# A change to a kernel

A Trainium2 kernel in raw Bass for eight cores. Each change is traced through the code before it is run; then its result is given, and at the end why.

## The inputs

From the reference program:

~~~python
D_MODEL = 2048
BATCH = 8
SEQ = 2048
DEPTH = 1
N_META = 16
POOL_WIDTH = D_MODEL // 2
POOL_WINDOWS = (2, 4, 8, 16)
N_POOL_GROUPS = len(POOL_WINDOWS)
POOL_GROUP_DIM = POOL_WIDTH // N_POOL_GROUPS
CONV_WIDTH = D_MODEL // 2
CONV_KERNEL = 31
D_FF = 4 * D_MODEL
IN_COLS = POOL_WIDTH + 2 * CONV_WIDTH + 2 * D_MODEL
RMS_EPS = 1e-6
LN_EPS = 1e-5
def setup_inputs(seed: int = 0) -> dict:
    key = jax.random.key(seed)
    ks = jax.random.split(key, 24)
    f32 = jnp.float32
    n = lambda k, shape, s: jax.random.normal(k, shape, f32) * s
    gain = lambda k, shape: 1.0 + 0.05 * jax.random.normal(k, shape, f32)
    return {
        "x": jax.random.normal(ks[0], (BATCH, SEQ, D_MODEL), f32),
        "meta": n(ks[1], (N_META, D_MODEL), 1.0),
        "g_pre_mix": gain(ks[2], (DEPTH, D_MODEL)),
        "w_in": n(ks[3], (DEPTH, D_MODEL, IN_COLS), D_MODEL ** -0.5),
        "w_pool_grp": n(ks[4], (DEPTH, N_POOL_GROUPS, POOL_GROUP_DIM, POOL_GROUP_DIM), POOL_GROUP_DIM ** -0.5),
        "pool_scale": gain(ks[5], (DEPTH, POOL_WIDTH)),
        "w_pool_out": n(ks[6], (DEPTH, POOL_WIDTH, D_MODEL), POOL_WIDTH ** -0.5),
        "w_dw": n(ks[7], (DEPTH, CONV_KERNEL, CONV_WIDTH), CONV_KERNEL ** -0.5),
        "b_dw": n(ks[8], (DEPTH, CONV_WIDTH), 0.02),
        "conv_ln_g": gain(ks[9], (DEPTH, CONV_WIDTH)),
        "conv_ln_b": n(ks[10], (DEPTH, CONV_WIDTH), 0.02),
        "w_conv_out": n(ks[11], (DEPTH, CONV_WIDTH, D_MODEL), CONV_WIDTH ** -0.5),
        "w_o": n(ks[12], (DEPTH, D_MODEL, D_MODEL), D_MODEL ** -0.5),
        "g_post_mix": gain(ks[13], (DEPTH, D_MODEL)),
        "g_pre_mlp": gain(ks[14], (DEPTH, D_MODEL)),
        "w_up": n(ks[15], (DEPTH, D_MODEL, D_FF), D_MODEL ** -0.5),
        "w_down": n(ks[16], (DEPTH, D_FF, D_MODEL), D_FF ** -0.5),
        "g_post_mlp": gain(ks[17], (DEPTH, D_MODEL)),
    }
~~~

## The kernel

This version passes the check below. Parts that the changes do not touch are left out, as marked.

~~~python
import contextlib
import itertools
import numpy as np
import concourse.bass as bass
import concourse.mybir as mybir
# ... lines 6 to 11 stand in the diff
D = 2048
SEQ = 2048
NMETA = 16
CW = 1024
KCONV = 31
TP = 1024
NPASS = SEQ // TP
RMS_EPS = 1e-6
# ... lines 20 to 23 left out
class Counts:
    def __init__(self):
        self.now = {}
        self.value = {}
        self.strict = False
    def restart(self, strict):
        self.now = {}
        self.strict = strict
    def up(self, sem, *step):
        n = self.now.get(sem, 0) + 1
        self.now[sem] = n
        assert self.value.setdefault((sem,) + step, n) == n, (sem, step)
        return 1
    def at(self, sem, *step):
        if self.strict:
            return self.value[(sem,) + step]
        return self.value.get((sem,) + step, 1)
class Dry:
    def then_inc(self, sem, n):
        return self
    def wait_ge(self, sem, n):
        return self
    def step(self, *a, **k):
# ... lines 47 to 49 left out
def build_program():
    nc = bass.Bass("TRN2", target_bir_lowering=False, dynamic_dma_scratch_size=DMA_SCRATCH)
    def din(name, shape):
        return nc.dram_tensor(name, list(shape), F32, kind="ExternalInput").ap()
# ... lines 54 to 61 left out
    w_up_d = din("w_up", [32, 128, 4096])
    w_dn_d = din("w_dn", [32, 128, 4096])
    out_d = nc.dram_tensor("out", [16, 128, SEQ], F32, kind="ExternalOutput").ap()
    h_d = nc.dram_tensor("h_keep", [16, 128, SEQ], F32, kind="Internal").ap()
# ... lines 66 to 72 stand in the diff
    ptr = [SB_BASE]
    def room(nbytes):
        at = ptr[0]
        ptr[0] += (nbytes + 31) // 32 * 32
        return at
    cst = sb(room(344 * 4), [128, 344], F32, "cst")
    wdw = cst[:, 0:248]
    gpm, gpl, gqm, gql = (cst[:, 248 + 16 * i:264 + 16 * i] for i in range(4))
    psc, bdw, lng, lnb = (cst[:, 312 + 8 * i:320 + 8 * i] for i in range(4))
    ones_f = sb(room(512), [128, 128], F32, "ones")
    eps = sb(room(12), [128, 3], F32, "eps")
    halo_z = sb(room(480), [128, 8, 15], F32, "haloz")
    halo_a = sb(room(480), [128, 8, 30], BF16, "haloa")
    wgrp = sb(room(4096), [128, 4, 2, 256], BF16, "wgrp")
    R0 = room(4 * 8192)
    U0 = room(32768)
    F0 = room(65536)
    H0 = room(32768)
    A0 = room(8 * 1056 * 2)
    P0 = room(16384)
# ... lines 93 to 100 stand in the diff
    gsb = [sb(F0 + 32768 * h + 16384, [128, 16, 512], BF16, f"gsb{h}") for h in range(2)]
    hid = sb(H0, [128, 16, TP], BF16, "hid")
    cc = sb(H0, [128, 8, TP], F32, "cc")
    pB = [[sb(H0 + 4096 * j + 2048 * h, [128, 512], BF16, f"pB{j}_{h}") for j in range(8)] for h in range(2)]
    hsq = sb(H0, [128, 8, 512], F32, "hsq")
    vst = sb(H0 + 16384, [128, 2, TP], F32, "vst")
    sgst = sb(H0 + 24576, [128, 2, TP], F32, "sgst")
    aa = sb(A0, [128, 8, 1056], BF16, "aa")
    pA = sb(P0, [128, 8, TP], BF16, "pA")
    def piece(i, name):
        return sb(S0 + 2048 * i, [128, 512], F32, name)
    acs, acq = piece(0, "acs"), piece(1, "acq")
    csq = [piece(2 + i, f"csq{i}") for i in range(2)]
    sa = [[sb(U0 + 16384 * (1 - h) + 2048 * i, [128, 512], F32, f"sa{h}{i}") for i in range(8)] for h in range(2)]
    idle = piece(4, "idle")
    tb = [piece(6 + i, f"tb{i}") for i in range(2)]
# ... lines 117 to 122 stand in the diff
    x_r = [accY, accH]
    n_r = [r_o, piece(9, "rn1")]
    i_r = [r_o, piece(7, "ri1")]
    xsq0 = [accY, accH]
    metaT = sb(S0 + 2048, [128, 16, 16], F32, "metaT")
    msq = sb(S0 + 3072, [128, 16, 16], F32, "msq")
    vm = sb(S0, [128, 8, 16], F32, "vm")
# ... lines 130 to 143 left out
    IN_AT = {"z": 0, "v": 4, "g": 8, "ga": 12, "gb": 20}
    RAW, NEXT = FRONT[:3], FRONT[3:6]
    SUMS_AT, ROOT_AT = (15, 2), (15, 3)
    SQUARES_AT = {(3, 3): (0, 1), (8, 3): (2, 3), (12, 0): (4, 5), (15, 0): (6, 7)}
# ... lines 148 to 162 stand in the diff
        for h in range(2):
            for og in range(4):
                ahead += [(("po", s, h, og), w_half_d[og]), (("co", s, h, og), w_half_d[4 + og])]
            if h == 0:
                ahead += [(("wo", s, 0, t), w_half_d[8 + t]) for t in range(8)]
# ... lines 168 to 179 stand in the diff
            after_pool[tile_no["wo", s, 1, t]] = s
    def cols(s, h):
        return slice(s * TP + h * 512, s * TP + h * 512 + 512)
    def groups(s):
        if s + 1 < NPASS:
            return [(0, 0, 512), (1, 0, 512)]
        return [(0, 0, 512), (1, 0, 256), (1, 256, 256)]
    LAST = NPASS - 1
    T = Counts()
    BK = {}
    with contextlib.ExitStack() as es:
        def semaphore(name):
            return es.enter_context(nc.semaphore("s_" + name))
        mm_done, act_done, dve_done = semaphore("mm_done"), semaphore("act_done"), semaphore("dve_done")
        tile_in = [semaphore(f"tile{i}") for i in range(8)]
# ... lines 195 to 201 left out
        h_kept = [semaphore(f"h_kept{i}") for i in range(2)]
# ... lines 203 to 206 left out
        def bank_of(*step):
            return banks[BK.get(step, 0)]
# ... lines 209 to 212 left out
        def tensor(e):
# ... lines 214 to 222 left out
            def next_bank(step, by):
                i = ring[0] % 6
                ring[0] += 1
                return take(i, step, by)
            def arrive(name):
                i = tile_no[name]
                e.wait_ge(tile_in[slot_of[i]], 16 * slot_use[i])
                return slots[slot_of[i]]
            def leave(name):
                T.value[("mm", "tile", tile_no[name])] = T.now["mm"]
            def group(step, by, w, n, c0, nk, rhs, pace=None, cols_n=512):
                bk = next_bank(step, by)
                for k in range(nk):
                    if pace is not None:
                        pace(k)
                    inst = e.matmul(bk[:, 0:cols_n], lhsT=w[:, k * n + c0:k * n + c0 + 128], rhs=rhs(k), start=(k == 0),
                                    stop=(k == nk - 1))
                inst.then_inc(mm_done, T.up("mm", *step))
            def raw_tile(kind, h, w):
                steps = [(kind, 0, oc, h) for oc in range(2)]
                bks = [next_bank(step, "act" if h == 1 and kind != "z" else "dve") for step in steps]
                for k in range(16):
# ... lines 245 to 248 left out
                    for oc in range(2):
                        inst = e.matmul(bks[oc], lhsT=w[:, k * 256 + oc * 128:k * 256 + oc * 128 + 128], rhs=raw[:, k, :],
# ... lines 251 to 253 left out
            def meta_group(kind, j, w, c0, i):
                step = ("m" + kind, j)
                bk = take(6 + i, step, "act")
# ... lines 257 to 260 left out
            def ones_sum(step, acc, by, bk=6, n=512, c0=0):
                b = take(bk, step, by)
                e.matmul(b[:, c0:c0 + n], lhsT=ones_f, rhs=acc, start=True, stop=True).then_inc(
                    mm_done, T.up("mm", *step))
# ... lines 265 to 284 left out
            for s in range(NPASS):
# ... lines 286 to 313 left out
                def group_maps():
                    if s == 0:
                        e.wait_ge(wgrp_in, 16)
                    for g in range(4):
                        e.wait_ge(dve_done, T.at("dve", "dsb", s, 2 * g + 1))
                        for h in range(2):
                            for dj in range(2):
                                bk = next_bank(("grp", s, 2 * g + dj, h), "act")
                                for kc in range(2):
                                    inst = e.matmul(bk, lhsT=wgrp[:, g, kc, dj * 128:(dj + 1) * 128],
# ... lines 324 to 349 left out
                def convolved(h, pr):
                    w = arrive(("co", s, h, pr // 2))
                    for j in (2 * pr, 2 * pr + 1):
                        pace = None
                        if j == 0:
                            pace = lambda k: e.wait_ge(act_done, T.at("act", "pB", s, h, k))
# ... lines 356 to 358 left out
                def out_tile(h, t):
                    w = arrive(("wo", s, h, t))
                    for oc in range(2):
                        pace = None
                        if t == 0 and oc == 0:
                            pace = lambda k: e.wait_ge(dve_done, T.at("dve", "m", s, h, k))
# ... lines 365 to 383 left out
                def up_tile(q, t, halves):
                    w = arrive(("up", s, q, t))
                    for oc in range(2):
                        for h in halves:
                            pace = None
                            if q == 0 and t == 0 and oc == 0:
                                pace = lambda k: e.wait_ge(act_done, T.at("act", "u2", s, h, k))
                            group(("up", s, q, 2 * t + oc, h), "act", w, 256, oc * 128, 16, lambda k: U[:, h, k, :], pace)
                            if q == 0 and t == 0 and oc == 0 and h == 0:
                                e.wait_ge(dve_done, T.at("dve", "ay", s, 1, 15))
# ... lines 394 to 437 stand in the diff
                            e.wait_ge(dve_done, T.at("dve", "af", s, g - 1, 15))
                            ones_sum(("NF", s, g - 1), (accY, accH)[h0][:, d0:d0 + n0], "act", 6, n0)
            last = len(groups(LAST)) - 1
            h, c0, n = groups(LAST)[last]
            e.wait_ge(dve_done, T.at("dve", "af", LAST, last, 15))
            ones_sum(("NF", LAST, last), (accY, accH)[h][:, c0:c0 + n], "act", 6, n)
        def scalar(e):
            def root(step, dst, n=512, bias=eps[:, 0:1]):
                e.wait_ge(mm_done, T.at("mm", *step))
                e.activation(out=dst, in_=bank_of(*step)[:, 0:n], func=AF.Sqrt, scale=1.0 / D,
                             bias=bias).then_inc(act_done, T.up("act", *step))
            def x_square(h, k):
# ... lines 450 to 456 left out
                e.activation(out=dst, in_=F[:, h, k, :], func=AF.Square).then_inc(act_done, T.up("act", "q0", h, k))
            e.wait_ge(dve_done, T.at("dve", "consts"))
            e.wait_ge(cst_in, 16)
            def raw_u(k):
                e.activation(out=raw[:, k, :], in_=F[:, 0, k, :], func=AF.Copy, scale=gpm[:, k:k + 1]).then_inc(
# ... lines 462 to 471 left out
            e.activation(out=msq, in_=metaT, func=AF.Square).then_inc(act_done, T.up("act", "msq"))
            def in_evict(kind, s, j, h):
                e.wait_ge(mm_done, T.at("mm", kind, s, j, h))
                bk = bank_of(kind, s, j, h)
                half = slice(h * 512, (h + 1) * 512)
                if kind == "v":
                    if j >= 2:
                        e.wait_ge(dve_done, T.at("dve", "glu", s, j - 2))
                    e.activation(out=vst[:, j % 2, half], in_=bk, func=AF.Copy).then_inc(
# ... lines 481 to 505 left out
            def meta_evict(kind, j):
                e.wait_ge(mm_done, T.at("mm", "m" + kind, j))
                bk = bank_of("m" + kind, j)
# ... lines 509 to 531 left out
            def ln_silu(s, h, j):
                e.wait_ge(dve_done, T.at("dve", "lnscale", s, h, j))
                e.activation(out=pB[h][j], in_=cc[:, j, h * 512:(h + 1) * 512], func=AF.Silu, scale=lng[:, j:j + 1],
                             bias=lnb[:, j:j + 1]).then_inc(act_done, T.up("act", "pB", s, h, j))
            n_hq = 0
            for s in range(NPASS):
                def first_tap(j):
                    e.wait_ge(dve_done, T.at("dve", "ahalo", s, j if j < 4 else 7))
                    e.activation(out=cc[:, j, :], in_=aa[:, j, 0:TP], func=AF.Identity,
                                 scale=wdw[:, j * KCONV:j * KCONV + 1], bias=bdw[:, j:j + 1]).then_inc(
# ... lines 542 to 590 left out
                for kind, t in FRONT[6 if s == 0 else 0:]:
# ... lines 592 to 594 left out
                    for oc in range(2):
                        for h in range(2):
                            in_evict(kind, s, 2 * t + oc, h)
                            if gate:
                                at = (n_gate, 2 * oc + h)
                                for j in SQUARES_AT.get(at, ()):
                                    conv_square(s, 0, j)
                                if at == ROOT_AT:
                                    ln_root(s, 0)
                    if s == 0 and kind in ("v", "g", "z"):
# ... lines 605 to 611 stand in the diff
                    if (kind, t) == ("z", 3):
                        first_tap(2)
                        first_tap(3)
                    if gate and n_gate in (4, 6):
# ... lines 616 to 623 left out
                def y_evict(h, oc):
                    e.wait_ge(mm_done, T.at("mm", "y", s, h, oc))
                    if oc == 0:
                        e.wait_ge(dve_done, T.at("dve", "m", s, h, 15))
                    bk = bank_of("y", s, h, oc)
                    e.activation(out=F[:, h, oc, :], in_=bk, func=AF.Copy).then_inc(act_done, T.up("act", "yc", s, h, oc))
                    e.activation(out=bk, in_=bk, func=AF.Square).then_inc(act_done, T.up("act", "yq", s, h, oc))
                def mlp_in(h, k):
# ... lines 632 to 634 left out
                    e.activation(out=U[:, h, k, :], in_=F[:, h, k, :], func=AF.Copy, scale=gpl[:, k:k + 1]).then_inc(
                        act_done, T.up("act", "u2", s, h, k))
                def h_square(h, k, n):
                    if k == 0:
                        if h == 0:
                            e.wait_ge(mm_done, T.at("mm", "NO", s, 1))
                    elif n >= 3:
                        e.wait_ge(dve_done, T.at("dve", "hqn", s, n - 3))
                    e.activation(out=(accY, accH)[h] if k == 0 else hqs[n % 3], in_=F[:, h, k, :],
                                 func=AF.Square).then_inc(act_done, T.up("act", "hq", s, h, k))
                def relu(q, jj, h, n):
                    e.wait_ge(mm_done, T.at("mm", "up", s, q, jj, h))
                    if n >= NRS:
                        e.wait_ge(dve_done, T.at("dve", "rs", s, n - NRS))
                    e.activation(out=rs[n % NRS], in_=bank_of("up", s, q, jj, h), func=AF.Relu).then_inc(
                        act_done, T.up("act", "up", s, q, jj, h))
# ... lines 651 to 681 left out
                for i in range(16):
                    relu(0, i, 1, n)
                    n += 1
                    for c in range(2):
                        h_square(i // 8, 2 * (i % 8) + c, nq)
# ... lines 687 to 710 stand in the diff
                        for i in range(32):
                            h, k = i // 16, i % 16
                            r = rowX_no(s + 1, h, k)
                            e.wait_ge(rowX_in[r % 3], 16 * (r // 3 + 1))
                            if i > 0:
                                e.wait_ge(dve_done, T.at("dve", "a1", s + 1, (i - 1) // 16, (i - 1) % 16))
                            e.activation(out=banks[7], in_=rowX[r % 3], func=AF.Square).then_inc(
                                act_done, T.up("act", "q1", s + 1, h, k))
                for g, (h, c0, w) in enumerate(groups(s)):
                    for oc in range(16):
                        part = F[:, h, oc, c0:c0 + w]
                        e.wait_ge(dve_done, T.at("dve", "dn3", s, g, oc, "sum"))
                        e.activation(out=bank_of("dn3", s, g, oc)[:, 0:w], in_=part, func=AF.Square).then_inc(
                            act_done, T.up("act", "fq", s, g, oc))
                        if s == LAST:
                            e.activation(out=part, in_=part, func=AF.Copy, scale=gql[:, oc:oc + 1]).then_inc(
# ... lines 727 to 736 stand in the diff
            def inverse(r, *step):
                e.wait_ge(act_done, T.at("act", *step))
                e.reciprocal(out=r, in_=r).then_inc(dve_done, T.up("dve", "inv", *step))
                e.wait_ge(dve_done, T.at("dve", "inv", *step))
            e.memset(ones_f, 1.0)
            e.memset(eps[:, 0:1], RMS_EPS)
            e.memset(eps[:, 1:2], LN_EPS)
            e.memset(eps[:, 2:3], 4.0 * RMS_EPS ** 1.5)
            e.memset(halo_a, 0.0).then_inc(dve_done, T.up("dve", "consts"))
            def raw_u(k):
                e.wait_ge(x1_in[k // 4], 16)
                if k == 0:
                    e.wait_ge(mm_done, T.at("mm", "v", 0, 1, 0))
                e.tensor_scalar(out=raw[:, k, :], in0=F[:, 1, k, :], scalar1=gpm[:, k:k + 1], scalar2=None,
                                op0=ALU.mult).then_inc(dve_done, T.up("dve", "ux", 1, k))
            def x_sum(h, k):
                acc = xsq0[h]
# ... lines 754 to 757 left out
            def scaled(h, k):
                e.scalar_tensor_tensor(out=U[:, h, k, :], in0=F[:, h, k, :], scalar=gpm[:, k:k + 1], in1=i_r[h],
                                       op0=ALU.mult, op1=ALU.mult).then_inc(dve_done, T.up("dve", "u", 0, h, k))
            def raw_evict(kind, h):
                half = slice(h * 512, (h + 1) * 512)
                for j in range(2):
                    e.wait_ge(mm_done, T.at("mm", kind, 0, j, h))
# ... lines 765 to 769 left out
                    e.tensor_tensor(out=out, in0=bank_of(kind, 0, j, h), in1=i_r[h], op=ALU.mult).then_inc(
                        dve_done, T.up("dve", kind, 0, j, h))
            def raw_scaled(kind):
                held = vst if kind == "v" else sgst
                for j in range(2):
                    e.wait_ge(act_done, T.at("act", kind, 0, j, 1))
                    e.tensor_tensor(out=held[:, j, 512:1024], in0=held[:, j, 512:1024], in1=i_r[1], op=ALU.mult).then_inc(
# ... lines 777 to 827 left out
            for s in range(NPASS):
# ... lines 829 to 879 left out
                        e.wait_ge(mm_done, T.at("mm", "tile", tile_no["gb", 0, 2]))
# ... lines 881 to 972 left out
                def square_hid(q, jj, h, n):
                    e.wait_ge(act_done, T.at("act", "up", s, q, jj, h))
                    e.tensor_tensor(out=hid[:, jj, h * 512:(h + 1) * 512], in0=rs[n % NRS], in1=rs[n % NRS],
                                    op=ALU.mult).then_inc(dve_done, T.up("dve", "hid", s, q, jj, h))
                    T.value[("dve", "rs", s, n)] = T.now.get("dve", 1)
# ... lines 978 to 1009 left out
                ahead = 12
# ... lines 1011 to 1071 left out
                for i in range(16):
                    square_hid(0, i, 1, n)
                    n += 1
                    for c in range(2):
                        h, k = i // 8, 2 * (i % 8) + c
# ... lines 1077 to 1096 stand in the diff
                                    acc = x_r[hh]
                                    e.wait_ge(act_done, T.at("act", "q1", s + 1, hh, k))
                                    if k == 0:
                                        e.tensor_copy(out=acc, in_=banks[7]).then_inc(
                                            dve_done, T.up("dve", "a1", s + 1, hh, 0))
                                    else:
                                        add(acc, banks[7], acc, "a1", s + 1, hh, k)
                def f_sum(g, oc):
                    h, c0, w = groups(s)[g]
                    acc = (accY, accH)[h][:, c0:c0 + w]
# ... lines 1107 to 1113 stand in the diff
                    r = rowV_no("U", s + 1, h, k)
                    e.wait_ge(rowV_in[r % 6], 16 * (r // 6 + 1))
                    e.scalar_tensor_tensor(out=U[:, h, k, :], in0=rowV[r % 6], scalar=gpm[:, k:k + 1],
                                           in1=n_r[h], op0=ALU.mult, op1=ALU.mult).then_inc(
                        dve_done, T.up("dve", "u", s + 1, h, k))
                for g, (h, c0, w) in enumerate(groups(s)):
                    for oc in range(17):
                        if oc < 16:
                            part = F[:, h, oc, c0:c0 + w]
                            e.wait_ge(mm_done, T.at("mm", "dn3", s, g, oc))
# ... lines 1124 to 1129 left out
                        if g > 0 and oc == 2:
                            h0, d0, w0 = groups(s)[g - 1]
# ... lines 1132 to 1139 left out
            last = len(groups(LAST)) - 1
            h, c0, w = groups(LAST)[last]
# ... lines 1142 to 1144 left out
        def gpsimd(e):
            for i, src in enumerate(tiles):
# ... lines 1147 to 1150 left out
                if i == tile_no["po", 0, 0, 0]:
                    e.wait_ge(halved, 16 * len(HALVED))
                if slot_before[i] is not None:
                    e.wait_ge(mm_done, T.at("mm", "tile", slot_before[i]))
                if i in after_conv:
                    for j in (4, 5, 6, 7):
# ... lines 1157 to 1163 stand in the diff
            e.dma_start(out=cst, in_=cst_d).then_inc(cst_in, 16)
            for g in range(8):
                e.dma_start(out=F[:, 0, 2 * g:2 * g + 2, :],
                            in_=x_d[2 * g:2 * g + 2].rearrange("k p t -> p k t")[:, :, cols(0, 0)]).then_inc(x0_in[g], 16)
            e.dma_start(out=metaT.rearrange("p k t -> p (k t)"), in_=meta_d).then_inc(meta_in, 16)
            e.wait_ge(tile_in[6], 16)
# ... lines 1170 to 1172 left out
            def keep_out(s, h, g):
                e.wait_ge(dve_done, T.at("dve", "fin", s, h, 4 * g + 3))
                e.dma_start(out=out_d[4 * g:4 * g + 4].rearrange("k p t -> p k t")[:, :, cols(s, h)],
                            in_=F[:, h, 4 * g:4 * g + 4, :]).then_inc(out_kept[h], 16)
# ... lines 1177 to 1181 left out
            def row_v(kind, s, h, k):
# ... lines 1183 to 1189 left out
                src = x_d if kind == "U" else h_d
                e.dma_start(out=rowV[n % 6], in_=src[k][:, cols(s, h)]).then_inc(rowV_in[n % 6], 16)
            for s in range(NPASS):
                e.wait_ge(mm_done, T.at("mm", "yb", s, 0, 15))
# ... lines 1194 to 1197 left out
                e.wait_ge(mm_done, T.at("mm", "yb", s, 1, 15))
# ... lines 1199 to 1204 left out
                e.dma_start(out=h_d.rearrange("k p t -> p k t")[:, :, cols(s, 0)], in_=F[:, 0, :, :]).then_inc(
                    h_kept[0], 16)
                e.wait_ge(dve_done, T.at("dve", "h", s, 1, 15))
# ... lines 1208 to 1218 stand in the diff
                    for h in range(2):
                        for k in range(16):
                            row_v("H", s, h, k)
# ... lines 1222 to 1228 stand in the diff
                    rowU_in[i], 16)
            for i in range(4):
                last_rows(0, i)
            for g, (h, c0, w) in enumerate(groups(LAST)):
                for i in range(4):
                    e.wait_ge(dve_done, T.at("dve", "fin", LAST, g, i))
                    at = LAST * TP + h * 512 + c0
                    e.dma_start(out=out_d[4 * i:4 * i + 4].rearrange("k p t -> p k t")[:, :, at:at + w],
                                in_=F[:, h, 4 * i:4 * i + 4, c0:c0 + w]).then_inc(out_kept[h], 16)
                    if h == 0:
                        last_rows(1, i)
            e.wait_ge(out_kept[0], 64 * NPASS)
            e.wait_ge(out_kept[1], 64 * NPASS + 64)
# ... lines 1242 to 1259 left out
        return np.asarray(v, dtype=np.float32).reshape(n, 128).T
# ... lines 1261 to 1265 left out
        np.asarray(w_dw, dtype=np.float32)[0].T.reshape(8, 128, KCONV).transpose(1, 0, 2).reshape(128, 8 * KCONV),
        chan(np.asarray(g_pre_mix)[0], 16), chan(np.asarray(g_pre_mlp)[0], 16), chan(np.asarray(g_post_mix)[0], 16),
        chan(np.asarray(g_post_mlp)[0], 16), chan(np.asarray(pool_scale)[0], 8), chan(np.asarray(b_dw)[0], 8),
        chan(np.asarray(conv_ln_g)[0], 8), chan(np.asarray(conv_ln_b)[0], 8)], axis=1)
# ... lines 1270 to 1290 left out
~~~

## The check

Each version is built for the chip and then run in the instruction-level simulator with its race detector on. The run must end, and the outputs must be finite and agree with the reference within bounds. A version can fail by a data race, a semaphore race, a deadlock, NaN or inf, wrong values, a read of memory that it has not written, or a refusal by the build. The simulator fills memory that was never written with NaN and refuses most reads of bytes that still belong to an earlier tile.

## Change 1, to the kernel above

~~~diff
--- before.py
+++ after.py
@@ -6,6 +6,7 @@
 from concourse.bass_utils import run_bass_kernel_spmd
 F32 = mybir.dt.float32
 BF16 = mybir.dt.bfloat16
+F16 = mybir.dt.float16
 AF = mybir.ActivationFunctionType
 ALU = mybir.AluOpType
 AX = mybir.AxisListType
@@ -66,7 +67,7 @@
     w_half_d = nc.dram_tensor("w_half", [16, 128, 4096], BF16, kind="Internal").ap()
     cnt = [0]
     def sb(off, shape, dt, name):
-        nbytes = int(np.prod(shape[1:])) * (2 if dt == BF16 else 4)
+        nbytes = int(np.prod(shape[1:])) * (4 if dt == F32 else 2)
         cnt[0] += 1
         assert off + nbytes <= SB_END, (name, off, nbytes)
         return nc.alloc_sbuf_tensor_at(f"{name}_{cnt[0]}", list(shape), dt, offset=off).ap()
@@ -93,8 +94,12 @@
     S0 = room(22528)
     SLOT_AT = [R0 + 8192 * i for i in range(4)] + [A0, A0 + 8192, P0, P0 + 8192]
     slots = [sb(SLOT_AT[i], [128, 4096], BF16, f"slot{i}") for i in range(8)]
+    slots_up = [sb(SLOT_AT[i], [128, 16, 256], F16, f"slotup{i}") for i in range(4)]
     U = sb(U0, [128, 2, 16, 512], BF16, "u")
     raw = sb(A0, [128, 16, 512], BF16, "raw")
+    un = sb(U0, [128, 2, 16, 512], F16, "un")
+    sm1, sm2, sm4 = (sb(A0 + 8192 * i, [128, 8, 512], F16, f"sm{i}") for i in range(3))
+    wsum = [sb(at, [128, 3, 8, 128], F16, "wsum") for at in (A0 + 24576, S0 + 4096)]
     F = sb(F0, [128, 2, 16, 512], F32, "f")
     zx = [sb(F0 + 4160 * i, [128, 1040], F32, f"zx{i}") for i in range(4)]
     gsa = [sb(F0 + 32768 * h, [128, 16, 512], BF16, f"gsa{h}") for h in range(2)]
@@ -117,6 +122,9 @@
     pt = [sb(S0 + 8192 + 4160 * i, [128, 1040], F32, f"pt{i}") for i in range(2)]
     accY, accH, r_o = piece(8, "accY"), piece(9, "accH"), piece(10, "ro")
     e4 = [piece(i, f"e4{i}") for i in range(2)]
+    r_h = [piece(i, f"rh{i}") for i in range(2)]
+    snap = [piece(i, f"snap{i}") for i in (5, 6, 7)] + [sb(A0 + 30720, [128, 512], F32, "snapx")] + [
+        piece(i, f"snap{i}") for i in (0, 1)]
     hqs = [piece(2 + i, f"hqs{i}") for i in range(3)]
     NRS = 3
     rs = [piece(5 + i, f"rs{i}") for i in range(NRS)]
@@ -148,15 +156,17 @@
     AHEAD = 3
     tiles, tile_no, slot_of, slot_use, slot_before = [], {}, [], [], []
     users = [[] for _ in range(8)]
+    tile_to = []
     def add_tile(name, src, slot):
         i = len(tiles)
+        tile_to.append(slots_up[slot].rearrange("p k c -> p (k c)") if name[0] == "up" and name[2] > 0 else slots[slot])
         tile_no[name] = i
         tiles.append(src)
         slot_of.append(slot)
         slot_before.append(users[slot][-1] if users[slot] else None)
         users[slot].append(i)
         slot_use.append(len(users[slot]))
-    after_conv, after_pool = {}, {}
+    after_conv, after_pool, after_sums = {}, {}, {}
     HALVED = [w_po_d[i] for i in range(4)] + [w_co_d[i] for i in range(4)] + [w_o_d[i] for i in range(8)]
     for s in range(NPASS):
         ahead = [((kind, s, t), w_in_d[IN_AT[kind] + t]) for kind, t in FRONT]
@@ -168,12 +178,16 @@
         ring = itertools.cycle(range(4))
         for i, (name, src) in enumerate(ahead):
             add_tile(name, src, i + 2 if s == 0 and i in (4, 5) else next(ring))
-        back = [(("wo", s, 1, t), w_half_d[8 + t]) for t in range(8)]
+        for t in range(8):
+            add_tile(("wo", s, 1, t), w_half_d[8 + t], t)
         for q in range(4):
-            back += [(("up", s, q, t), w_up_d[q * 8 + t]) for t in range(8)]
-            back += [(("dn", s, q, t), w_dn_d[q * 8 + t]) for t in range(8)]
-        for i, (name, src) in enumerate(back):
-            add_tile(name, src, i % 8)
+            for t in range(8):
+                add_tile(("up", s, q, t), w_up_d[q * 8 + t], t if q == 0 else t % 4)
+            for t in range(8):
+                add_tile(("dn", s, q, t), w_dn_d[q * 8 + t], t if q == 3 else t % 4)
+            if q == 3:
+                for t in range(4, 8):
+                    after_sums[tile_no["dn", s, 3, t]] = s
         for t in (4, 5):
             after_conv[tile_no["wo", s, 1, t]] = s
         for t in (6, 7):
@@ -394,44 +408,81 @@
                                 ones_sum(("NO", s, 1), accY, "act")
                     if 1 in halves:
                         leave(("up", s, q, t))
-                def dn_tile(q, t, halves):
+                def dn_first(q, steps, w):
+                    at = [next_bank(step, "dve") for step, oc, h in steps]
+                    for k0, k1 in ((0, 14), (14, 16)):
+                        for bk, (step, oc, h) in zip(at, steps):
+                            for k in range(k0, k1):
+                                e.wait_ge(act_done, T.at("act", "hid", s, q, k, h))
+                                inst = e.matmul(bk, lhsT=w[:, k * 256 + oc * 128:k * 256 + oc * 128 + 128],
+                                                rhs=hid[:, k, h * 512:(h + 1) * 512], start=(k == 0), stop=(k == 15))
+                            if k1 == 16:
+                                inst.then_inc(mm_done, T.up("mm", *step))
+                def dn_tile(q, t):
                     w = arrive(("dn", s, q, t))
-                    for oc in range(2):
-                        for h in halves:
-                            pace = None
+                    if t == 0 and q > 0:
+                        dn_first(q, [(("dn", s, q, oc, h), oc, h) for oc in range(2) for h in range(2)], w)
+                    else:
+                        for oc in range(2):
+                            for h in range(2):
+                                pace = None
+                                if t == 0 and oc == 0:
+                                    pace = lambda k: e.wait_ge(dve_done, T.at("dve", "hid", s, q, k, h))
+                                group(("dn", s, q, 2 * t + oc, h), "dve", w, 256, oc * 128, 16,
+                                      lambda k: hid[:, k, h * 512:(h + 1) * 512], pace)
                             if t == 0 and oc == 0:
-                                pace = lambda k: e.wait_ge(dve_done, T.at("dve", "hid", s, q, k, h))
-                            group(("dn", s, q, 2 * t + oc, h), "act" if q == 0 else "dve", w, 256, oc * 128, 16,
-                                  lambda k: hid[:, k, h * 512:(h + 1) * 512], pace)
+                                e.wait_ge(dve_done, T.at("dve", "ah", s, 1, 15))
+                                ones_sum(("NH", s, 0), accY, "act")
+                                ones_sum(("NH", s, 1), accH, "act", 7)
                     leave(("dn", s, q, t))
+                def product(step, by, rhs, w):
+                    bk = next_bank(step, by)
+                    for k in range(8):
+                        inst = e.matmul(bk, lhsT=w(k), rhs=rhs(k), start=(k == 0), stop=(k == 7))
+                    inst.then_inc(mm_done, T.up("mm", *step))
+                def seven(q):
+                    for t in range(8):
+                        arrive(("up", s, q, t))
+                        w, ws = slots_up[t % 4], wsum[t % 2]
+                        if q == 1 and t == 0:
+                            e.wait_ge(dve_done, T.at("dve", "un", s, 1, 15))
+                        product(("p1", s, q, t), "act", lambda k: un[:, 0, k, :], lambda k: w[:, k, 0:128])
+                        product(("p2", s, q, t), "dve", lambda k: un[:, 0, 8 + k, :], lambda k: w[:, 8 + k, 0:128])
+                        e.wait_ge(dve_done, T.at("dve", "wsum1", s, q, t))
+                        product(("p6", s, q, t), "dve", lambda k: sm2[:, k, :], lambda k: ws[:, 1, k, :])
+                        e.wait_ge(dve_done, T.at("dve", "wsum2", s, q, t))
+                        product(("p7", s, q, t), "dve", lambda k: un[:, 1, k, :], lambda k: w[:, k, 128:256])
+                        product(("p5", s, q, t), "dve", lambda k: sm1[:, k, :], lambda k: ws[:, 0, k, :])
+                        product(("p3", s, q, t), "dve", lambda k: sm4[:, k, :], lambda k: w[:, 8 + k, 128:256])
+                        leave(("up", s, q, t))
+                        e.wait_ge(dve_done, T.at("dve", "wsum3", s, q, t))
+                        product(("p4", s, q, t), "dve", lambda k: un[:, 1, 8 + k, :], lambda k: ws[:, 2, k, :])
+                        if q == 2 and t == 0 and s + 1 < NPASS:
+                            e.wait_ge(dve_done, T.at("dve", "a1", s + 1, 1, 15))
+                            ones_sum(("N1", s + 1, 0), accY, "act")
+                            ones_sum(("N1", s + 1, 1), accH, "act")
                 for q in range(4):
                     if q == 0:
                         for h in range(2):
                             for t in range(8):
                                 up_tile(0, t, (h,))
                     else:
-                        for t in range(8):
-                            up_tile(q, t, (0, 1))
-                            if q == 1 and t == 0:
-                                e.wait_ge(dve_done, T.at("dve", "ah", s, 1, 15))
-                                ones_sum(("NH", s, 0), accY, "act")
-                                ones_sum(("NH", s, 1), accH, "act", 7)
-                            if q == 2 and t == 0 and s + 1 < NPASS:
-                                e.wait_ge(dve_done, T.at("dve", "a1", s + 1, 1, 15))
-                                ones_sum(("N1", s + 1, 0), accY, "act")
-                                ones_sum(("N1", s + 1, 1), accH, "act")
+                        seven(q)
                     if q < 3:
                         for t in range(8):
-                            dn_tile(q, t, (0, 1))
+                            dn_tile(q, t)
                 for g, (h, c0, n) in enumerate(groups(s)):
                     for t in range(8):
                         w = arrive(("dn", s, 3, t))
-                        for oc in range(2):
-                            pace = None
-                            if t == 0 and oc == 0 and c0 == 0:
-                                pace = lambda k: e.wait_ge(dve_done, T.at("dve", "hid", s, 3, k, h))
-                            group(("dn3", s, g, 2 * t + oc), "dve", w, 256, oc * 128, 16,
-                                  lambda k: hid[:, k, h * 512 + c0:h * 512 + c0 + n], pace, n)
+                        if t == 0 and g == 0:
+                            dn_first(3, [(("dn3", s, g, oc), oc, 0) for oc in range(2)], w)
+                        else:
+                            for oc in range(2):
+                                pace = None
+                                if t == 0 and oc == 0 and c0 == 0:
+                                    pace = lambda k: e.wait_ge(act_done, T.at("act", "hid", s, 3, k, h))
+                                group(("dn3", s, g, 2 * t + oc), "dve", w, 256, oc * 128, 16,
+                                      lambda k: hid[:, k, h * 512 + c0:h * 512 + c0 + n], pace, n)
                         leave(("dn", s, 3, t))
                         if t == 0 and g > 0:
                             h0, d0, n0 = groups(s)[g - 1]
@@ -605,7 +656,7 @@
                         for oc in range(2):
                             meta_evict(kind, 2 * t + oc)
                     if s > 0 and (kind, t) == ("v", 0):
-                        root(("NF", s - 1, 1), e4[1], bias=0.0)
+                        root(("NF", s - 1, 1), e4[1])
                     if s > 0 and (kind, t) == ("z", 1):
                         first_tap(0)
                         first_tap(1)
@@ -687,24 +738,30 @@
                         if 2 * (i % 8) + c > 0:
                             nq += 1
                 for h in range(2):
-                    e.wait_ge(h_kept[h], 16 * (s + 1))
-                for oc in range(16):
-                    for h in range(2):
-                        e.wait_ge(mm_done, T.at("mm", "dn", s, 0, oc, h))
-                        e.activation(out=F[:, h, oc, :], in_=bank_of("dn", s, 0, oc, h), func=AF.Copy).then_inc(
-                            act_done, T.up("act", "dn", s, 0, oc, h))
+                    root(("NH", s, h), r_h[h])
+                e.wait_ge(dve_done, T.at("dve", "dn", s, 0, 15, 1))
+                def relu_square(q, t, oc, h, n):
+                    j = 2 * t + oc
+                    e.wait_ge(dve_done, T.at("dve", "up", s, q, j, h))
+                    e.activation(out=snap[n % 6], in_=snap[n % 6], func=AF.Relu).then_inc(
+                        act_done, T.up("act", "relu", s, q, j, h))
+                    e.wait_ge(act_done, T.at("act", "relu", s, q, j, h))
+                    e.activation(out=hid[:, j, h * 512:(h + 1) * 512], in_=snap[n % 6], func=AF.Square).then_inc(
+                        act_done, T.up("act", "hid", s, q, j, h))
+                    T.value[("act", "snap", s, n)] = T.now["act"]
                 for q in range(1, 4):
-                    for jj in range(16):
-                        for h in range(2):
-                            relu(q, jj, h, n)
-                            n += 1
-                        if q == 1 and jj == 1:
-                            for h in range(2):
-                                e.wait_ge(mm_done, T.at("mm", "NH", s, h))
-                                e.activation(out=e4[h], in_=bank_of("NH", s, h), func=AF.Square,
-                                             scale=4.0 * RMS_EPS ** 0.5 / D, bias=eps[:, 2:3]).then_inc(
-                                    act_done, T.up("act", "NH", s, h))
-                        if q == 2 and jj == 1 and s + 1 < NPASS:
+                    for t in range(8):
+                        n = ((q - 1) * 8 + t) * 4
+                        e.wait_ge(mm_done, T.at("mm", "p1", s, q, t))
+                        if n >= 6:
+                            e.wait_ge(act_done, T.at("act", "snap", s, n - 6))
+                        e.activation(out=snap[n % 6], in_=bank_of("p1", s, q, t), func=AF.Copy).then_inc(
+                            act_done, T.up("act", "p1", s, q, t))
+                        relu_square(q, t, 0, 0, n + 1)
+                        relu_square(q, t, 1, 1, n + 3)
+                        relu_square(q, t, 1, 0, n)
+                        relu_square(q, t, 0, 1, n + 2)
+                        if q == 2 and t == 1 and s + 1 < NPASS:
                             root(("N1", s + 1, 0), n_r[0])
                             root(("N1", s + 1, 1), n_r[1])
                     if q == 1 and s + 1 < NPASS:
@@ -727,10 +784,10 @@
                                 act_done, T.up("act", "fg", s, g, oc))
                         if g > 0 and oc == 1:
                             h0, d0, w0 = groups(s)[g - 1]
-                            root(("NF", s, g - 1), e4[h0][:, d0:d0 + w0], w0, bias=0.0)
+                            root(("NF", s, g - 1), e4[h0][:, d0:d0 + w0], w0)
             last = len(groups(LAST)) - 1
             h, c0, w = groups(LAST)[last]
-            root(("NF", LAST, last), e4[h][:, c0:c0 + w], w, bias=0.0)
+            root(("NF", LAST, last), e4[h][:, c0:c0 + w], w)
         def vector(e):
             def add(out, a, b, *step):
                 return e.tensor_tensor(out=out, in0=a, in1=b, op=ALU.add).then_inc(dve_done, T.up("dve", *step))
@@ -1077,20 +1134,109 @@
                         if k > 0:
                             h_sum(h, k, nq)
                             nq += 1
+                for h in range(2):
+                    inverse(r_h[h], "NH", s, h)
+                r_2 = [accY, accH]
+                for h in range(2):
+                    e.tensor_tensor(out=r_2[h], in0=r_h[h], in1=r_h[h], op=ALU.mult).then_inc(
+                        dve_done, T.up("dve", "r2", s, h))
+                def unit(h, k):
+                    if h == 0 and k == 0:
+                        e.wait_ge(mm_done, T.at("mm", "up", s, 0, 15, 1))
+                    e.scalar_tensor_tensor(out=un[:, h, k, :], in0=F[:, h, k, :], scalar=gpl[:, k:k + 1], in1=r_h[h],
+                                           op0=ALU.mult, op1=ALU.mult).then_inc(dve_done, T.up("dve", "un", s, h, k))
+                def tok_sums(k):
+                    e.wait_ge(dve_done, T.at("dve", "un", s, 1, 8 + k))
+                    e.tensor_tensor(out=sm1[:, k, :], in0=un[:, 1, k, :], in1=un[:, 1, 8 + k, :], op=ALU.add).then_inc(
+                        dve_done, T.up("dve", "sm1", s, k))
+                    e.wait_ge(dve_done, T.at("dve", "sm1", s, k))
+                    e.tensor_tensor(out=sm2[:, k, :], in0=sm1[:, k, :], in1=un[:, 0, k, :], op=ALU.subtract).then_inc(
+                        dve_done, T.up("dve", "sm2", s, k))
+                    e.tensor_tensor(out=un[:, 1, k, :], in0=un[:, 0, k, :], in1=un[:, 1, k, :], op=ALU.subtract).then_inc(
+                        dve_done, T.up("dve", "sm3", s, k))
+                    e.wait_ge(dve_done, T.at("dve", "sm2", s, k))
+                    e.tensor_tensor(out=sm4[:, k, :], in0=un[:, 0, 8 + k, :], in1=sm2[:, k, :], op=ALU.subtract).then_inc(
+                        dve_done, T.up("dve", "sm4", s, k))
+                def w_sum(q, t, i):
+                    w, to = slots_up[t % 4], wsum[t % 2]
+                    b11, b12, b21, b22 = w[:, 0:8, 0:128], w[:, 0:8, 128:256], w[:, 8:16, 0:128], w[:, 8:16, 128:256]
+                    if i == 0:
+                        n = tile_no["up", s, q, t]
+                        e.wait_ge(tile_in[slot_of[n]], 16 * slot_use[n])
+                        if t >= 2:
+                            e.wait_ge(mm_done, T.at("mm", "p4", s, q, t - 2))
+                        elif q > 1:
+                            e.wait_ge(mm_done, T.at("mm", "p4", s, q - 1, t + 6))
+                    elif i != 2:
+                        e.wait_ge(dve_done, T.at("dve", f"wsum{i // 2}", s, q, t))
+                    out, a, b = ((to[:, 0], b12, b11), (to[:, 1], b22, to[:, 0]), (b12, b22, b12), (to[:, 2], b21, to[:, 1]))[i]
+                    e.tensor_tensor(out=out, in0=a, in1=b, op=ALU.subtract).then_inc(
+                        dve_done, T.up("dve", f"wsum{i}", s, q, t))
+                def plus(to, a, read, q, t, *step):
+                    e.wait_ge(mm_done, T.at("mm", read, s, q, t))
+                    add(to, bank_of(read, s, q, t), a, *step)
+                def combine(q, t, ahead):
+                    n = ((q - 1) * 8 + t) * 4
+                    low, c11, high, c22 = (snap[(n + i) % 6] for i in range(4))
+                    e.wait_ge(act_done, T.at("act", "p1", s, q, t))
+                    plus(c11, low, "p2", q, t, "up", s, q, 2 * t, 0)
+                    T.value[("dve", "p2", s, q, t)] = T.now.get("dve", 1)
+                    if ahead:
+                        w_sum(q, t + 1, 0)
+                    e.wait_ge(dve_done, T.at("dve", "up", s, q, 2 * t, 0))
+                    plus(low, low, "p6", q, t, "p6", s, q, t)
+                    if ahead:
+                        w_sum(q, t + 1, 1)
+                    e.wait_ge(dve_done, T.at("dve", "p6", s, q, t))
+                    if n >= 4:
+                        e.wait_ge(act_done, T.at("act", "snap", s, n - 4))
+                    plus(high, low, "p7", q, t, "p7", s, q, t)
+                    if ahead:
+                        w_sum(q, t + 1, 2)
+                    e.wait_ge(dve_done, T.at("dve", "p7", s, q, t))
+                    plus(low, low, "p5", q, t, "low", s, q, t)
+                    if n >= 4:
+                        e.wait_ge(act_done, T.at("act", "snap", s, n - 3))
+                    plus(c22, high, "p5", q, t, "up", s, q, 2 * t + 1, 1)
+                    T.value[("dve", "p5", s, q, t)] = T.now.get("dve", 1)
+                    if ahead:
+                        w_sum(q, t + 1, 3)
+                    e.wait_ge(dve_done, T.at("dve", "low", s, q, t))
+                    plus(low, low, "p3", q, t, "up", s, q, 2 * t + 1, 0)
+                    T.value[("dve", "p3", s, q, t)] = T.now.get("dve", 1)
+                    e.wait_ge(dve_done, T.at("dve", "up", s, q, 2 * t + 1, 1))
+                    plus(high, high, "p4", q, t, "up", s, q, 2 * t, 1)
+                    T.value[("dve", "p4", s, q, t)] = T.now.get("dve", 1)
+                for oc in range(16):
+                    for k in (2 * oc, 2 * oc + 1):
+                        if k < 16:
+                            unit(0, k)
+                            unit(1, k)
+                    for h in range(2):
+                        if oc == 0:
+                            e.wait_ge(h_kept[h], 16 * (s + 1))
+                            e.wait_ge(dve_done, T.at("dve", "r2", s, h))
+                        e.wait_ge(mm_done, T.at("mm", "dn", s, 0, oc, h))
+                        e.wait_ge(dve_done, T.at("dve", "un", s, h, oc))
+                        e.tensor_tensor(out=F[:, h, oc, :], in0=bank_of("dn", s, 0, oc, h), in1=r_2[h],
+                                        op=ALU.mult).then_inc(dve_done, T.up("dve", "dn", s, 0, oc, h))
+                    if oc >= 8:
+                        tok_sums(oc - 8)
                 for q in range(1, 4):
-                    for jj in range(16):
-                        for h in range(2):
-                            square_hid(q, jj, h, n)
-                            n += 1
-                        if q == 2 and jj == 2 and s + 1 < NPASS:
+                    for i in range(4):
+                        w_sum(q, 0, i)
+                    for t in range(8):
+                        if q == 1 and t == 0:
+                            e.wait_ge(dve_done, T.at("dve", "sm4", s, 7))
+                        combine(q, t, t < 7)
+                        if q == 2 and t == 1 and s + 1 < NPASS:
                             inverse(n_r[0], "N1", s + 1, 0)
                             inverse(n_r[1], "N1", s + 1, 1)
                     if q < 3:
                         for oc in range(16):
                             for h in range(2):
                                 e.wait_ge(mm_done, T.at("mm", "dn", s, q, oc, h))
-                                if q > 0:
-                                    add(F[:, h, oc, :], bank_of("dn", s, q, oc, h), F[:, h, oc, :], "dn", s, q, oc, h)
+                                add(F[:, h, oc, :], bank_of("dn", s, q, oc, h), F[:, h, oc, :], "dn", s, q, oc, h)
                                 if q == 1 and s + 1 < NPASS:
                                     i = oc * 2 + h
                                     hh, k = i // 16, i % 16
@@ -1107,7 +1253,11 @@
                     e.wait_ge(act_done, T.at("act", "fq", s, g, oc))
                     if oc > 0:
                         e.wait_ge(dve_done, T.at("dve", "af", s, g, oc - 1))
-                    add(acc, bank_of("dn3", s, g, oc)[:, 0:w], e4[h][:, c0:c0 + w] if oc == 0 else acc, "af", s, g, oc)
+                    if oc == 0:
+                        e.tensor_copy(out=acc, in_=bank_of("dn3", s, g, oc)[:, 0:w]).then_inc(
+                            dve_done, T.up("dve", "af", s, g, oc))
+                    else:
+                        add(acc, bank_of("dn3", s, g, oc)[:, 0:w], acc, "af", s, g, oc)
                     T.value[("dve", "dn3", s, g, oc)] = T.now.get("dve", 1)
                 def next_u(i):
                     h, k = i // 16, i % 16
@@ -1157,7 +1307,9 @@
                         e.wait_ge(dve_done, T.at("dve", "tap", after_conv[i], j, 1, KCONV - 1))
                 if i in after_pool:
                     e.wait_ge(mm_done, T.at("mm", "ya", after_pool[i], 1, 15))
-                e.dma_start(out=slots[slot_of[i]], in_=src).then_inc(tile_in[slot_of[i]], 16)
+                if i in after_sums:
+                    e.wait_ge(act_done, T.at("act", "hid", after_sums[i], 3, 14, 1))
+                e.dma_start(out=tile_to[i], in_=src).then_inc(tile_in[slot_of[i]], 16)
                 if 8 <= i < 8 + len(HALVED):
                     e.dma_start(out=w_half_d[i - 8], in_=HALVED[i - 8]).then_inc(halved, 16)
         def sync(e):
@@ -1208,11 +1360,11 @@
                 e.dma_start(out=h_d.rearrange("k p t -> p k t")[:, :, cols(s, 1)], in_=F[:, 1, :, :]).then_inc(
                     h_kept[1], 16)
                 if s < LAST:
-                    e.wait_ge(dve_done, T.at("dve", "ah", s, 1, 15))
+                    e.wait_ge(mm_done, T.at("mm", "p4", s, 1, 7))
                     for h in range(2):
                         for k in range(16):
                             row_x(s + 1, h, k)
-                    e.wait_ge(dve_done, T.at("dve", "hid", s, 3, 15, 1))
+                    e.wait_ge(act_done, T.at("act", "hid", s, 3, 14, 1))
                     for h in range(2):
                         for k in range(16):
                             row_v("U", s + 1, h, k)
@@ -1222,7 +1374,7 @@
                             if k % 4 == 3 and k > 3:
                                 keep_out(s, h, k // 4 - 1)
                         keep_out(s, h, 3)
-            e.wait_ge(mm_done, T.at("mm", "up", LAST, 3, 15, 1))
+            e.wait_ge(mm_done, T.at("mm", "p4", LAST, 3, 7))
             def last_rows(h, i):
                 e.dma_start(out=rowU[:, 4 * i:4 * i + 4, :],
                             in_=h_d[4 * i:4 * i + 4].rearrange("k p t -> p k t")[:, :, cols(LAST, h)]).then_inc(
~~~

### Trace

1. Hunks in order.
- F16 is added, and `sb` counts 4 bytes only for F32.
- New aliases: `slots_up` over slots 0-3, `un` over U0, `sm1/2/4` at A0, `wsum` at A0+24576 and S0+4096, `r_h`, and six `snap` buffers.
- Tile ring: up tiles of q>0 and dn tiles of q<3 use slots `t % 4`. dn q=3 uses all eight, and slots 4-7 are gated by `after_sums`.
- PE: `dn_first`, and `seven(q)` with seven products per tile. NH moves into dn q=0.
- ACT: NH becomes a root, and p1 eviction plus relu and square go into `hid`. NF bias becomes eps.
- DVE: `unit`, `tok_sums`, `w_sum`, `combine`; dn q=0 is scaled by `r_2`; the first `af` is a copy.
- gpsimd DMAs go to `tile_to[i]`. sync waits move to p4 and act hid.

2. Space. A0 holds 8·1056·2 = 16896 bytes and P0 follows with 16384, ending at A0+33280. The `sm` buffers end at A0+24576, `wsum[0]` at A0+30720, and `snapx` at A0+32768. `wsum[1]` is 6144 bytes, exactly pieces 2, 3 and 4. No room is added.

3. Is the algebra right? With A blocks from `un` and T1 = b12−b11, T2 = b22−T1, T3 = b22−b12 and to[2] = b21−T2, the last has the opposite sign to Winograd's T4, and `combine` adds p4. C11 = p1+p2, C12 = p1+p6+p5+p3, C21 = p1+p6+p7+p4, C22 = p1+p6+p7+p5. The labels match: `low` goes to (2t+1, h0), `high` to (2t, h1). T3 overwrites b12 in the slot, and p7 reads 128:256 of k<8 there. The values agree.

4. Scale. q=0 squares unnormalised values, so dn q=0 needs r², which `r_2` supplies. The others use normalised `un`, and then NF with plain eps is consistent. `r_2` lies in accY/accH. NH sums read those on PE, ACT's root waits on them, and `inverse` waits on the root before `r2` is written. PE issues NH after two dn groups, and DVE needs NH only before it evicts dn; six banks hold these, so no cycle appears.

5. Are the `sm` writes safe against old slots 4-7? `unit` first waits `T.at("mm", "up", s, 0, 15, 1)`, the last read of those tiles. The refill by dn q=3 waits `T.at("act", "hid", after_sums[i], 3, 14, 1)`. In the ACT order (0,0), (1,1), (1,0), (0,1), that is the final step of tile 7, which needs p4. Both ends are closed.

6. `snap` rotation. Tile T has n = 4T. ACT writes snap[n%6] after snap n−6, the last square of tile T−2. `c11` follows the act p1 wait. `high` waits n−4 and `c22` waits n−3. At T=1, snap[4] is `r_h[0]`; its last readers, `unit`, precede p1 through `un s,1,15`. For T=8 (q=2, t=0), n=32 reuses indices by the same waits. This rotation holds.

7. `tok_sums` against PE. sm3 overwrites un[:,1,k], read only by p7. sm2 is read by p6 after PE waits `wsum1`, which DVE issues after every sum, and the counter is cumulative. p1 and p2 read only un[:,0]. `wsum[t%2]` is rewritten after p4 of t−2, or of t+6 in the previous q.

8. Who else reads a slot now? `w_sum` reads `slots_up` on DVE: wsum3 reads `b21 = w[:, 8:16, 0:128]`. On PE the tile is released thus: `product(("p3", ...))`, `leave(("up", s, q, t))`, and only then `e.wait_ge(dve_done, T.at("dve", "wsum3", s, q, t))`. `leave` records the mm count at p3. gpsimd waits that count through `slot_before` before loading tile t+4 into the slot. Does reaching p3 imply wsum3 has read b21?

9. Middle trip, t=3. The ring has six banks and seven products per tile, so p3(t) at position 7t+5 takes the bank of position 7t−1, p4(t−1). Its reader is DVE's p4 add of tile t−1. In `combine(q, t-1, True)`, `w_sum(q, t, 3)` is issued before the p3 and p4 adds, and dve_done at that p4 count includes wsum3(t). So p3(t) follows wsum3(t) for t = 1 to 7, given that `take` waits for the previous reader (its body is left out).

10. First trip, t=0. `for i in range(4): w_sum(q, 0, i)` runs before `combine`. p3(q,0) at position 5 takes position −1, the last dn bank of q−1, whose reader is the DVE step ("dn", s, q−1, 15, 1). That precedes all four w_sums. Bank waits aside, PE's waits up to p3 are the one in `arrive`, for q=1 the one on `un`, wsum1 before p6 and wsum2 before p7. p7, p5 and p3 follow with banks from positions −3, −2 and −1, all dn. None names wsum3, and DVE issues wsum3 after wsum2. Nothing puts the wsum3 read before completion of p3(q,0).

11. Following it to the write: up(q,4) has slot 4 % 4 = 0 and `slot_before` = up(q,0). Its DMA waits mm ≥ p3(q,0) and writes all 8192 bytes of slot 0, b21 included. gpsimd's earlier waits for up(q,1..3) are on dn tiles of q−1. `after_conv`, `after_pool` and `after_sums` do not contain this tile. So DVE's read of slot 0 and the DMA write are unordered, for q = 1, 2, 3 and both passes. In time, 24 matmuls of 512 columns lie between, far longer than one wsum3; the bytes would normally be right, but no semaphore makes them so.

12. Remaining places. Casting F32 to F16 by DMA is issued from gpsimd, where the Trainium skill's page "DMA: Bandwidth & Descriptors" allows casts. F16 matmuls use F16 for both operands. Every DVE op takes at most one PSUM input. `dn_first` opens four groups (two for q=3), each in a bank of its own, so the bank-wide clearing does no harm. It waits act hid for each k in each half before use. The placements of rowX, rowV and rowU are left out.

13. Weighing. Operands, algebra, `snap` and `wsum` reuse look sound. The one unclosed ordering is wsum3 of tile 0 in each q>0 against the refill of slot 0, released at p3. A detector working from semaphore order should report it as a data race in pass 0, q=1; one looking only at overlap in time could miss it. The forecast is a data race.

Verdict before the run: it fails with a data race (chance of passing: 30 in 100).

### Result

The version failed with a data race.

~~~text
RaceCondition: Single-core race (core 0)
WRITE(slotup0_15_57) without proper synchronization with prior op READ(slotup0_15_57) which is DVE instruction #901, but this WRITE is only synchronized with DVE instructions through #900. The current op is SDMA packets on SWDGE queue 0 (qPoolDynamic) engines 0,1,2,3,4,5,6,7,8,9,10,11,12,13,14,15 (#97 on engine 0).
Prior Instruction I-21406 : DVE TensorTensor out=[dt.float16@wsum_25_67_set+2048:[[3072, 128], [1, 1024]]] in=[dt.float16@slotup0_15_57_set+2048:[[4096, 128], [256, 8], [1, 128]], dt.float16@wsum_25_67_set+1024:[[3072, 128], [1, 1024]]] op=AluOpType.subtract  update:S[s_dve_done]++1
Current Instruction I-25673 :  PL DMACopy out=[dt.float16@slotup0_15_57_set:[[4096, 128], [1, 4096]]] in=[dt.float32@w_up_set+6291456:[[4096, 128], [1, 4096]]] queue=qPoolDynamic mode=Copy oob_is_err=True cce_op=AluOpType.bypass single_packet=False ant_dge_precooked=False  update:S[s_tile0]+=16
~~~

## Trying a fix

Steps 8 to 11 found this. DVE #901, which reads slotup0 and writes wsum at +2048, is wsum3 of tile (q=1, t=0). The DMA from w_up offset 6291456, 12 tiles of 524288, refills slot 0 with tile (1, 4), synchronized only through #900. The release belongs after p4.

~~~diff
--- before.py
+++ after.py
@@ -455,7 +455,7 @@
                         product(("p5", s, q, t), "dve", lambda k: sm1[:, k, :], lambda k: ws[:, 0, k, :])
                         product(("p3", s, q, t), "dve", lambda k: sm4[:, k, :], lambda k: w[:, 8 + k, 128:256])
-                        leave(("up", s, q, t))
                         e.wait_ge(dve_done, T.at("dve", "wsum3", s, q, t))
                         product(("p4", s, q, t), "dve", lambda k: un[:, 1, 8 + k, :], lambda k: ws[:, 2, k, :])
+                        leave(("up", s, q, t))
                         if q == 2 and t == 0 and s + 1 < NPASS:
                             e.wait_ge(dve_done, T.at("dve", "a1", s + 1, 1, 15))
@@ -762,5 +762,5 @@
                         relu_square(q, t, 1, 0, n)
                         relu_square(q, t, 0, 1, n + 2)
-                        if q == 2 and t == 1 and s + 1 < NPASS:
+                        if q == 2 and t == 0 and s + 1 < NPASS:
                             root(("N1", s + 1, 0), n_r[0])
                             root(("N1", s + 1, 1), n_r[1])
~~~

PE starts p4 only after wsum3, so p4's count covers the read; p4 needs no refill. A hidden deadlock is likely: both N1 sums use bank 6 after tile (2, 0), while ACT reads the first only after tile 1, which PE has not started. The second edit moves the roots to t == 0, after p4 of tile 0. Left-out row buffers and fp16 error remain the risks. Chance of passing: 66 in 100.

The patched version passed the check.

The run confirms that releasing the slot after p4 closes the reported race; the version was not run on a chip. This cures the fault. The refill no longer overlaps p4, which reads no slot: that is the price of carrying the order through PE's count. The second hunk rests on a guess at the left-out body of `take`. No run tested either hunk alone, so the predicted deadlock is not proven.

## Why change 1 failed

The rule, in the code and the message alike: a slot's refill must be ordered after every engine's last read or write of the slot, through the release count or a wait of the refill itself. Before the change only PE read the up tiles, so the count of its last matmul on the slot was enough. The change made DVE a second reader.

The N1 hunk follows a second rule, which no run tested alone: a bank's reader must not wait for work that its writer issues after needing the bank again.

On a chip nothing orders the pair either, but 24 matmuls of 512 columns separate the `wsum2` wait from the release. Corruption is unlikely and not run.

The trace in hindsight. Steps 8, 10 and 11 decided it, and they hold: the read, the missing wait and the refill. Step 9 rests on the left-out body of `take`. Recounted, positions 7t+5 and 7t−1 and the 24 matmuls hold.

Missed: both N1 `ones_sum` calls use bank 6 after tile 0 of q=2, while the change put ACT's roots at `t == 1`, behind tile 1's p1. The old roots came at `jj == 1`, the last part of tile 0. If `take` waits for the bank's reader, PE stalls before p1: likely a deadlock, which the race in q=1 would have hidden. The patched version puts the roots back behind tile 0.

Settled: the detector flags missing order despite the time gap.

To carry over. When a change gives a buffer a second reading engine, check that the recorded release count follows a wait on that engine's last read or write of the buffer, or that the refill itself waits for that access; check it separately for the first tile, where no bank reuse supplies the order. When an evicting step moves to a later tile, check that a second use of its bank does not wait for it earlier.
